# A change to a kernel

A Trainium2 kernel in raw Bass. Each change is traced through the code before it is run; then its result is given, and at the end why.

## The inputs

From the reference program:

~~~python
D_MODEL = 1024
BATCH = 1
SEQ = 512
DEPTH = 1
CHUNK = 64
QBLK = 128
N_HEADS_A = 4
HEAD_DIM_A = 64
V_DIM_A = 2 * HEAD_DIM_A
ATTN_WIDTH = N_HEADS_A * V_DIM_A
CONV_WIDTH = D_MODEL // 2
CONV_K = 31
N_REL_BUCKETS = 32
REL_MAX_DIST = 128
N_GROUPS = 8
EXPERTS_PER_GROUP = 8
N_EXPERTS = N_GROUPS * EXPERTS_PER_GROUP
TOP_K = 2
D_EXPERT = D_MODEL // 2
MOE_BLK = 128
EPS = 1e-6
Q_COLS = N_HEADS_A * 2 * HEAD_DIM_A
K_COLS = N_HEADS_A * 2 * HEAD_DIM_A
V_COLS = ATTN_WIDTH
GLU_COLS = 2 * CONV_WIDTH
GATE_COLS = 2 * D_MODEL
IN_COLS = Q_COLS + K_COLS + V_COLS + GLU_COLS + GATE_COLS
kernel_name = "hybrid_diffattn_conformer_hmoe_block"
_drawn_inputs = setup_inputs
def setup_inputs(seed: int = 0) -> dict:
    key = jax.random.key(seed)
    ks = jax.random.split(key, 26)
    def nrm(k, shape, scale):
        return jax.random.normal(k, shape, jnp.float32) * scale
    L, D = DEPTH, D_MODEL
    return {
        "x": nrm(ks[0], (BATCH, SEQ, D), 1.0),
        "w_in": nrm(ks[1], (L, D, IN_COLS), D ** -0.5),
        "lambda_q1": nrm(ks[2], (L, HEAD_DIM_A), 0.1),
        "lambda_k1": nrm(ks[3], (L, HEAD_DIM_A), 0.1),
        "lambda_q2": nrm(ks[4], (L, HEAD_DIM_A), 0.1),
        "lambda_k2": nrm(ks[5], (L, HEAD_DIM_A), 0.1),
        "g_subln": 1.0 + nrm(ks[6], (L, V_DIM_A), 0.02),
        "rel_bias": nrm(ks[7], (N_REL_BUCKETS, N_HEADS_A), 0.2),
        "w_attn_up": nrm(ks[8], (L, ATTN_WIDTH, D), ATTN_WIDTH ** -0.5),
        "w_dw": nrm(ks[9], (L, CONV_K, CONV_WIDTH), CONV_K ** -0.5),
        "b_dw": nrm(ks[10], (L, CONV_WIDTH), 0.02),
        "g_conv_ln": 1.0 + nrm(ks[11], (L, CONV_WIDTH), 0.02),
        "b_conv_ln": nrm(ks[12], (L, CONV_WIDTH), 0.02),
        "w_conv_pw2": nrm(ks[13], (L, CONV_WIDTH, D), CONV_WIDTH ** -0.5),
        "b_conv_pw2": nrm(ks[14], (L, D), 0.02),
        "w_out": nrm(ks[15], (L, D, D), D ** -0.5),
        "g_mix": 1.0 + nrm(ks[16], (L, D), 0.02),
        "g_ffn": 1.0 + nrm(ks[17], (L, D), 0.02),
        "w_router_group": nrm(ks[18], (L, D, N_GROUPS), D ** -0.5),
        "b_router_group": nrm(ks[19], (L, N_GROUPS), 0.01),
        "w_router_expert": nrm(ks[20], (L, D, N_EXPERTS), D ** -0.5),
        "b_router_expert": nrm(ks[21], (L, N_EXPERTS), 0.01),
        "w_exp_gate": nrm(ks[22], (L, N_EXPERTS, D, D_EXPERT), D ** -0.5),
        "w_exp_up": nrm(ks[23], (L, N_EXPERTS, D, D_EXPERT), D ** -0.5),
        "w_exp_down": nrm(ks[24], (L, N_EXPERTS, D_EXPERT, D), D_EXPERT ** -0.5),
        "g_final": 1.0 + nrm(ks[25], (D,), 0.02),
    }
def setup_inputs(seed=0):
    import zlib
    import numpy as np
    out = dict(_drawn_inputs(seed))
    spreads = {}
    factors = {'g_subln': 10.534,
     'g_conv_ln': 13.082,
     'b_conv_ln': 13.62,
     'b_conv_pw2': 10.194,
     'b_router_group': 25.118,
     'b_router_expert': 30.363,
     'g_final': 7.924,
     'lambda_k2': 2.728,
     'g_ffn': 5.582}
    for name, (base, spread) in spreads.items():
        noise = np.random.default_rng([zlib.crc32(name.encode()), seed]).standard_normal(out[name].shape)
        drawn = base * np.exp(spread * noise) if base else spread * noise
        out[name] = __import__('jax').numpy.asarray(drawn.astype(out[name].dtype))
    for name, factor in factors.items():
        out[name] = (out[name] * factor).astype(out[name].dtype)
    return out
~~~

## The kernel

This version passes the check below. Parts that the changes do not touch are left out, as marked.

~~~python
import math
from contextlib import ExitStack
import numpy as np
import concourse.bass as bass
from concourse import mybir
F32 = mybir.dt.float32
I32 = mybir.dt.int32
U32 = mybir.dt.uint32
ALU = mybir.AluOpType
ACT = mybir.ActivationFunctionType
X = mybir.AxisListType.X
P = 128
SEQ, D = 512, 1024
T = SEQ // P
KD = D // P
CHUNK = 64
HEADS, HD, VD = 4, 64, 128
CW = 512
KC = CW // P
TAPS = 31
BUCKETS, MAX_DIST = 32, 128
GROUPS, EPG = 8, 8
NE = GROUPS * EPG
DE = 512
BLK = 64
MAXB = 80
NW = 512
EPS = 1e-6
LAM_INIT = 0.8 - 0.6 * math.exp(0.0)
NEG = -3.0e38
FAR = 1.0e6
NBANK = 3
VEC_ROWS = [("g_mix", KD), ("b_pw2", KD), ("b_dw", KC), ("g_ln", KC), ("b_ln", KC), ("g_sub", 1)]
VEC, NVEC = {}, 0
# ... lines 35 to 37 left out
CONST = {}
# ... lines 39 to 43 left out
NCONST = _at
def constants():
    c = np.zeros((P, NCONST), np.float32)
    def put(name, value):
        a, w = CONST[name]
        value = np.asarray(value, np.float32)
        c[:value.shape[0], a:a + w] = value
    p = np.arange(P)[:, None]
    put("ident", np.eye(P))
    put("flip", np.eye(P)[::-1])
    put("before", p < np.arange(P)[None])
    put("ones", np.ones((P, P)))
    put("pos", np.tile(np.arange(BLK), (P, 1)))
    put("block", np.tile(np.arange(MAXB + 1), (P, 1)))
    put("lane8", np.tile(np.arange(EPG), (P, 1)))
    tk = np.arange(2 * T)[None]
    put("row", 2 * (2 * (P * (tk // 2) + p) + tk % 2) + 1)
    put("half", p // BLK - 1)
    put("mask", np.where(np.arange(P)[None] // CHUNK > p // CHUNK, NEG, 0.0))
    rel = np.arange(5 * P) - (SEQ - 1)
    n = np.abs(rel)
    exact = BUCKETS // 4
    nf = np.maximum(n, 1).astype(np.float32)
    large = exact + (np.log(nf / np.float32(exact)) / np.float32(math.log(MAX_DIST / exact))
                     * np.float32(exact)).astype(np.int32)
    bucket = np.where(rel > 0, BUCKETS // 2, 0) + np.where(n < exact, n, np.minimum(large, 2 * exact - 1))
    put("bucket", np.arange(BUCKETS)[:, None] == bucket[None])
    return c
def plan():
    tiles = [("vec", 0)]
    tiles += [("xT", c) for c in range(KD)]
    tiles += [("glu_b", m) for m in range(KC)] + [("strip", h) for h in range(HEADS)]
    tiles += [("glu_a", m) for m in range(KC)]
    tiles += [("q", m) for m in range(HEADS)] + [("k", m) for m in range(HEADS)]
    tiles += [("v", t) for t in range(T)]
    for m in range(2 * KD):
        tiles.append(("gate", m))
        if m == 5:
            tiles.append(("mean", 0))
        if m == 8:
            tiles.append(("var", 0))
    for m in range(KD):
        tiles += [("yc", m), ("ya", m)]
    for t in range(T):
        tiles += [("out", 2 * t), ("out", 2 * t + 1)]
    for t in range(T):
        tiles += [("hT", 2 * t), ("hT", 2 * t + 1)]
    return tiles
PLAN = plan()
AT = {key: n for n, key in enumerate(PLAN)}
CHUNKS = ["glu_b", "glu_a", "q", "k", "v", "g0", "g1", "g2", "g3", "pw2", "up", "o0", "o1"]
LAST_TILE = {"glu_b": ("glu_b", 3), "glu_a": ("glu_a", 3), "q": ("q", 3), "k": ("k", 3), "v": ("v", 3),
             "g0": ("gate", 3), "g1": ("gate", 7), "g2": ("gate", 11), "g3": ("gate", 15),
             "pw2": ("yc", KD - 1), "up": ("ya", KD - 1), "o0": ("out", 6), "o1": ("out", 7)}
NRING = 3
def block_kernel(nc, a, out):
    def ap(name):
        return a[name]
    y_dram = nc.dram_tensor("expert_rows", [4 * SEQ, D // 2], F32, kind="Internal").ap()
    bias_dram = nc.dram_tensor("bias_rows", [HEADS, 5 * P], F32, kind="Internal").ap()
    with ExitStack() as ctx:
        def sb(name, shape, dt=F32):
            return ctx.enter_context(nc.sbuf_tensor("sb_" + name, shape, dt))
        def ps(name, shape):
            return ctx.enter_context(nc.psum_tensor("ps_" + name, shape, F32))
        def sem(name):
            return ctx.enter_context(nc.semaphore(name))
        consts = sb("consts", [P, NCONST])
        x = sb("x", [P, T, D])
        hT = sb("hT", [P, KD, SEQ])
        ring = sb("ring", [P, NRING, KD, NW])
        moe_w = sb("moe_w", [P, 6, 4, DE])
        v_sb = sb("v_sb", [P, T, CW])
        scratch = sb("scratch", [P, 4096])
        pad = sb("pad", [P, KC, SEQ + TAPS - 1])
        conv = sb("conv", [P, KC, SEQ])
        strip = sb("strip", [P, HEADS, SEQ])
        g_ffn = sb("g_ffn", [P, D])
        small = sb("small", [P, 512])
        rows29 = sb("rows29", [NVEC, P])
        taps_row = sb("taps_row", [TAPS, CW])
        rb_sb = sb("rb_sb", [BUCKETS, HEADS])
        lam_in = sb("lam_in", [P, 4, HD])
        w_r = sb("w_r", [P, KD, GROUPS + NE])
        b_r = sb("b_r", [P, GROUPS + NE])
        vec = sb("vec", [P, NVEC])
        taps = sb("taps", [P, KC, TAPS])
        def const(name, rows=P):
            at, w = CONST[name]
            return consts[0:rows, at:at + w]
        ident = const("ident")
        dense = moe_w[:, :, :, :].rearrange("p a b c -> p (a b c)")
        gates = dense[:, 0:16 * SEQ].rearrange("p (m s) -> p m s", s=SEQ)
        qT = dense[:, 16 * SEQ:20 * SEQ].rearrange("p (m s) -> p m s", s=SEQ)
        kT = dense[:, 20 * SEQ:24 * SEQ].rearrange("p (m s) -> p m s", s=SEQ)
        xn = dense[:, 0:T * D].rearrange("p (t d) -> p t d", t=T)
        sig_b = scratch[:, 0:2048].rearrange("p (m s) -> p m s", s=SEQ)
        s_sb = scratch[:, 0:2048].rearrange("p (b m s) -> p b m s", b=2, m=2)
        a_sb = scratch[:, 2048:3072].rearrange("p (b s) -> p b s", b=2)
        aT = scratch[:, 3072:4096].rearrange("p (b s) -> p b s", b=2)
        oT = pad[:, :, 0:SEQ]
        h2 = hT[:, :, :].rearrange("p c s -> p (c s)").rearrange("p (t d) -> p t d", t=T)
        onehot2 = scratch[:, 0:512].rearrange("p (t k s) -> p t k s", t=T, k=2)
        onehot = scratch[:, 512:768].rearrange("p (t s) -> p t s", t=T)
        rows_sb = scratch[:, 768:1280]
        hTb = scratch[:, 1280:1792].rearrange("p (c s) -> p c s", s=P)
        sig = scratch[:, 1792:2048]
        gsig = scratch[:, 2048:2304]
        act = scratch[:, 2304:2560]
        actT = scratch[:, 2560:2816].rearrange("p (c s) -> p c s", s=P)
        y_sb = scratch[:, 2816:3840].rearrange("p (b s) -> p b s", b=2)
        g_fin = g_ffn
        def h2T(t):
            return dense[:, t * D:(t + 1) * D].rearrange("p (c s) -> p c s", s=P)
        spare = [[v_sb[:, :, :].rearrange("p t n -> p (t n)"), 0], [conv[:, :, :].rearrange("p t n -> p (t n)"), 0],
                 [strip[:, :, :].rearrange("p t n -> p (t n)"), 0]]
        def temp(*shape, rows=P):
            n = math.prod(shape)
            place = next(s for s in spare if s[1] + n <= 2048)
            view = place[0][0:rows, place[1]:place[1] + n]
            place[1] += n
            if len(shape) == 2:
                view = view.rearrange("p (a b) -> p a b", b=shape[1])
            if len(shape) == 3:
                view = view.rearrange("p (a b c) -> p a b c", b=shape[1], c=shape[2])
            if len(shape) == 4:
                view = view.rearrange("p (a b c d) -> p a b c d", b=shape[1], c=shape[2], d=shape[3])
            return view
        at_row, ge = temp(2 * T, P), temp(2 * T, MAXB + 1)
        in_block, at_pos = temp(2 * T, MAXB), temp(2 * T, BLK)
        hot_e, hot_sum = temp(2, T, NE), temp(T, NE)
        logits, sel, rank = temp(T, GROUPS + NE), temp(T, GROUPS, EPG), temp(T, NE)
        g_e, hot_g, hot_1, hot_2, le = (temp(T, EPG) for _ in range(5))
        gbest, code, m1, m2, d_e, gden, eden = (temp(T) for _ in range(7))
        eblk_b, table_m = temp(P, rows=NE), temp(MAXB, rows=NE)
        ecount, eblk, eend, ecmp = temp(1, rows=NE), temp(1, rows=NE), temp(1, rows=NE), temp(SEQ // BLK, rows=NE)
        first_slot, dest64, dblk, dpos = temp(NE), temp(2 * T), temp(2 * T), temp(2 * T)
        bank = [ps(f"proj{i}", [P, 512]) for i in range(NBANK)]
        ps_s = ps("scores", [P, 2, 512])
        ps_t = ps("aT", [P, 512])
        ps_o = ps("o", [P, 512])
        ps_oT = ps("oT", [P, P])
        ps_gu, ps_rows, ps_hTb = bank
        ps_actT = ps_t
        ps_y, ps_slots = ps_s[:, 0, :], ps_s[:, 1, :]
        in_const, in_small, in_bcast = sem("in_const"), sem("in_small"), sem("in_bcast")
        in_x = [sem(f"in_x{t}") for t in range(T)]
        in_ring = [sem(f"in_ring{i}") for i in range(NRING)]
        in_router = sem("in_router")
        bias_out, in_strip = sem("bias_out"), sem("in_strip")
        tile_done = sem("tile_done")
        bank_out = [sem(f"bank_out{i}") for i in range(NBANK)]
        link_v = sem("link_v")
        link_s = sem("link_s")
        x_sq, x_rms, xn_ready = sem("x_sq"), sem("x_rms"), sem("xn_ready")
        tick_set = sem("tick_set")
        eps_set, conv_step, var_step = sem("eps_set"), sem("conv_step"), sem("var_step")
        vec_ready = sem("vec_ready")
        rb_done, rb_ready = sem("rb_done"), sem("rb_ready")
        lam_sum, lam_exp = sem("lam_sum"), sem("lam_exp")
        pad_zero = sem("pad_zero")
        scores_done = sem("scores_done")
        max_ready, exp_ready = sem("max_ready"), sem("exp_ready")
        a_ready, aT_done, aT_ready = sem("a_ready"), sem("aT_done"), sem("aT_ready")
        o_done, o_sq, o_rms = sem("o_done"), sem("o_sq"), sem("o_rms")
        on_ready, oT_done, oT_ready = sem("on_ready"), sem("oT_done"), sem("oT_ready")
        xc_ready, sq_ready = sem("xc_ready"), sem("sq_ready")
        ln_std, ln_ready, u_ready = sem("ln_std"), sem("ln_ready"), sem("u_ready")
        gate_ready, merged = sem("gate_ready"), sem("merged")
        x2_sq, x2_rms = sem("x2_sq"), sem("x2_rms")
        h2_ready = sem("h2_ready")
        logits_done, g_exp_in, g_exp = sem("logits_done"), sem("g_exp_in"), sem("g_exp")
        e_exp_in, e_exp = sem("e_exp_in"), sem("e_exp")
        hot_ready, count_done = sem("hot_ready"), sem("count_done")
        nblk_ready, start_done = sem("nblk_ready"), sem("start_done")
        table_in, table_done, slots_in, slots_done = sem("table_in"), sem("table_done"), sem("slots_in"), sem("slots_done")
        in_w = [sem(f"in_w{i}") for i in range(6)]
        gu_used, down_used = sem("gu_used"), sem("down_used")
        hot_b, rows_done, rows_ready = sem("hot_b"), sem("rows_done"), sem("rows_ready")
        hTb_done, hTb_ready = sem("hTb_done"), sem("hTb_ready")
        sig_b_ready, act_ready = sem("sig_b_ready"), sem("act_ready")
        actT_done, actT_ready = sem("actT_done"), sem("actT_ready")
        y_ready, idx_ready, y_out = sem("y_ready"), sem("idx_ready"), sem("y_out")
        routed = sem("routed")
        loop_v = sem("loop_v")
        in_gfin, in_y = sem("in_gfin"), [sem(f"in_y{t}") for t in range(T)]
        z_ready, z_sq, z_rms, fin_ready, out_done = sem("z_ready"), sem("z_sq"), sem("z_rms"), sem("fin_ready"), sem("out_done")
        col = [0]
        def cols(n):
            col[0] += n
            assert col[0] <= 512
            return small[:, col[0] - n:col[0]]
        ssq, rms, rstd = cols(T), cols(T), cols(T)
        lam_dot, lam_e, neg_lam, gsub = cols(2), cols(2), cols(1), cols(1)
        nmax, esum, erec = cols(4), cols(4), cols(4)
        osq, orms, orstd = cols(2), cols(2), cols(2)
        ssq2, rms2, rstd2 = cols(T), cols(T), cols(T)
        ssq3, rms3, rstd3 = cols(T), cols(T), cols(T)
        wts = cols(2 * T)
        dest = cols(2 * T)
        small_i = sb("small_i", [P, MAXB], I32)
        count_i = sb("count_i", [1, 1], I32)
        slots = sb("slots", [P, MAXB])
        idx = sb("idx", [P, 2], U32)
        tick = sb("tick", [1, 1])
        onorm = sb("onorm", [P, 2, P])
        sq2 = sb("sq2", [P, 2, SEQ])
        ln = sb("ln", [P, SEQ])
        eps_col = small[:, 511:512]
        w_in = ap("w_in")[0].rearrange("(c p) n -> p c n", p=P)
        OQ, OK, OV, OG = 0, 512, 1024, 1536
        chunk_src = {
            "glu_b": w_in[:, :, OG + CW:OG + 2 * CW], "glu_a": w_in[:, :, OG:OG + CW],
            "q": w_in[:, :, OQ:OQ + NW], "k": w_in[:, :, OK:OK + NW], "v": w_in[:, :, OV:OV + NW],
        }
        for j in range(4):
            at = OG + 2 * CW + j * NW
            chunk_src[f"g{j}"] = w_in[:, :, at:at + NW]
        w_out = ap("w_out")[0].rearrange("(c p) n -> p c n", p=P)
        chunk_src["o0"], chunk_src["o1"] = w_out[:, :, 0:NW], w_out[:, :, NW:D]
        def chunk(name):
            i = CHUNKS.index(name) % NRING
            if name in ("up", "pw2"):
                return ring[:, i, :, :].rearrange("p (c h) n -> p c (h n)", c=KC)
            return ring[:, i, :, :]
        def chunk_ready(eng, name):
            n = CHUNKS.index(name)
            eng.wait_ge(in_ring[n % NRING], 16 * (n // NRING + 1))
        def tile_ready(eng, kind, m):
            eng.wait_ge(tile_done, AT[kind, m] + 1)
        def copied(kind, m):
            return bank_out[AT[kind, m] % NBANK]
        def tile_out(eng, kind, m):
            eng.wait_ge(copied(kind, m), AT[kind, m] // NBANK + 1)
        def bank_of(kind, m):
            return bank[AT[kind, m] % NBANK]
        STEPS = HEADS * T
        block = ctx.enter_context(nc.Block())
        @block.sync
        def _(sp):
            for t in range(T):
                sp.dma_start(x[:, t, :], ap("x")[0, t * P:(t + 1) * P, :]).then_inc(in_x[t], 16)
            for n, name in enumerate(CHUNKS):
                if n >= NRING:
                    tile_ready(sp, *LAST_TILE[CHUNKS[n - NRING]])
                if name in ("up", "pw2"):
                    src = ap("w_attn_up" if name == "up" else "w_conv_pw2")[0].rearrange("(c p) n -> p c n", p=P)
                    sp.dma_start(chunk(name), src).then_inc(in_ring[n % NRING], 16)
                else:
                    sp.dma_start(chunk(name), chunk_src[name]).then_inc(in_ring[n % NRING], 16)
                if name == "q":
                    sp.dma_start(g_ffn[:, :], ap("g_ffn")[0].partition_broadcast(P)).then_inc(in_router, 16)
                    sp.dma_start(b_r[:, 0:GROUPS], ap("b_router_group")[0].partition_broadcast(P)).then_inc(in_router, 16)
                    sp.dma_start(b_r[:, GROUPS:], ap("b_router_expert")[0].partition_broadcast(P)).then_inc(in_router, 16)
                    sp.dma_start(w_r[:, :, 0:GROUPS],
                                 ap("w_router_group")[0].rearrange("(p c) n -> p c n", c=KD)).then_inc(in_router, 16)
                    sp.dma_start(w_r[:, :, GROUPS:],
                                 ap("w_router_expert")[0].rearrange("(p c) n -> p c n", c=KD)).then_inc(in_router, 16)
            sp.wait_ge(routed, 1)
            sp.dma_start(g_fin[:, :], ap("g_final").partition_broadcast(P)).then_inc(in_gfin, 16)
            nblk = sp.value_load(count_i[0:1, 0:1], min_val=1, max_val=MAXB)
            wg = ap("w_exp_gate")[0].rearrange("e (p h c) f -> e h p c f", h=2, c=4)
            wu = ap("w_exp_up")[0].rearrange("e (p h c) f -> e h p c f", h=2, c=4)
            wd = ap("w_exp_down")[0].rearrange("e (h j p) n -> e h p j n", h=2, p=P)
            with sp.Fori(0, nblk) as b:
                e = sp.value_load(small_i[0:1, bass.ds(b, 1)], min_val=0, max_val=NE - 1)
                for half in range(2):
                    sp.wait_ge(routed, 1)
                    sp.wait_ge(gu_used, 2 * b)
                    for i, w in ((2 * half, wg), (2 * half + 1, wu)):
                        sp.dma_start(moe_w[:, i, :, :],
                                     w[bass.ds(e, 1), half].rearrange("e p c f -> (e p) c f")).then_inc(in_w[i], 16)
                for half in range(2):
                    sp.wait_ge(routed, 1)
                    sp.wait_ge(down_used, b)
                    sp.dma_start(moe_w[:, 4 + half, :, :].rearrange("p (j q) n -> p j (q n)", j=2),
                                 wd[bass.ds(e, 1), half].rearrange("e p j n -> (e p) j n")).then_inc(in_w[4 + half], 16)
            sp.wait_ge(y_out, 16 * nblk)
            for t in range(T):
                dst = dense[:, t * 2048:(t + 1) * 2048]
                sp.dma_start(dst, y_dram[4 * t * P:4 * (t + 1) * P, :].rearrange("(p r) n -> p (r n)", r=4))\
                    .then_inc(in_y[t], 16)
            for t in range(T):
                sp.wait_ge(fin_ready, t + 1)
                sp.dma_start(out[0, t * P:(t + 1) * P, :], x[:, t, :]).then_inc(out_done, 16)
            sp.wait_ge(out_done, 16 * T)
        @block.gpsimd
        def _(pool):
            pool.memset(pad[:, :, 0:TAPS - 1], 0.0).then_inc(pad_zero, 1)
            pool.memset(tick[:, :], 0.0).then_inc(tick_set, 1)
            pool.wait_ge(tick_set, 1)
            pool.wait_ge(rb_ready, 2)
            pool.dma_start(bias_dram, scratch[0:HEADS, 0:5 * P]).then_inc(bias_out, 16)
            pool.wait_ge(bias_out, 16)
            for h in range(HEADS):
                row = bias_dram[h, 0:SEQ]
                pool.dma_start(strip[:, h, :], bass.AP(tensor=row.tensor, offset=row.offset, ap=[[1, P], [1, SEQ]]))\
                    .then_inc(in_strip, 16)
            pool.wait_ge(routed, 1)
            nblk = pool.value_load(count_i[0:1, 0:1], min_val=1, max_val=MAXB)
            with pool.Fori(0, nblk) as b:
                pool.wait_ge(y_ready, b + 1)
                pool.indirect_dma_start(
                    out=y_dram, out_offset=bass.IndirectOffsetOnAxis(ap=idx[:, 0:1], axis=0),
                    in_=y_sb[:, 0, :], in_offset=None, bounds_check=4 * SEQ - 1, oob_is_err=False).then_inc(y_out, 16)
        @block.scalar
        def _(act_e):
            n_link = [0]
            def link(ins):
                n_link[0] += 1
                ins.then_inc(link_s, 1)
                act_e.wait_ge(link_s, n_link[0])
            act_e.dma_start(consts[:, :], ap("consts")).then_inc(in_const, 16)
            at = 0
            for name, rows in VEC_ROWS:
                src = {"g_mix": "g_mix", "b_pw2": "b_conv_pw2", "b_dw": "b_dw", "g_ln": "g_conv_ln",
                       "b_ln": "b_conv_ln", "g_sub": "g_subln"}[name]
                act_e.dma_start(rows29[at:at + rows, :], ap(src)[0].rearrange("(r p) -> r p", p=P)).then_inc(in_small, 16)
                at += rows
            act_e.dma_start(taps_row[:, :], ap("w_dw")[0]).then_inc(in_small, 16)
            act_e.dma_start(rb_sb[:, :], ap("rel_bias")).then_inc(in_small, 16)
            for j, name in enumerate(("lambda_q1", "lambda_k1", "lambda_q2", "lambda_k2")):
                act_e.dma_start(lam_in[:, j, :], ap(name)[0].partition_broadcast(P)).then_inc(in_bcast, 16)
            act_e.wait_ge(eps_set, 1)
            for t in range(T):
                act_e.wait_ge(in_x[t], 16)
                act_e.activation(xn[:, t, :], x[:, t, :], ACT.Square, scale=D ** -0.5,
                                 accum_out=ssq[:, t:t + 1]).then_inc(x_sq, 1)
            act_e.wait_ge(x_sq, T)
            act_e.activation(rms, ssq, ACT.Sqrt, bias=eps_col).then_inc(x_rms, 1)
            act_e.wait_ge(rb_done, 1)
            act_e.activation(scratch[0:HEADS, 0:512], ps_s[0:HEADS, 0, :], ACT.Copy).then_inc(rb_ready, 1)
            act_e.activation(scratch[0:HEADS, 512:640], ps_s[0:HEADS, 1, 0:P], ACT.Copy).then_inc(rb_ready, 1)
            act_e.wait_ge(vec_ready, 1)
            for c in range(0, KD, 2):
                tile_ready(act_e, "xT", c)
                act_e.activation(hT[:, c, :], bank_of("xT", c)[:, :], ACT.Copy,
                                 scale=vec[:, VEC["g_mix"] + c:VEC["g_mix"] + c + 1]).then_inc(copied("xT", c), 1)
            act_e.wait_ge(bias_out, 16)
            for m in range(KC):
                tile_ready(act_e, "glu_b", m)
                act_e.activation(sig_b[:, m, :], bank_of("glu_b", m)[:, :], ACT.Sigmoid).then_inc(copied("glu_b", m), 1)
            act_e.wait_ge(lam_sum, 2)
            act_e.activation(lam_e, lam_dot, ACT.Exp).then_inc(lam_exp, 1)
            for m in range(HEADS):
                tile_ready(act_e, "q", m)
                act_e.activation(qT[:, m, :], bank_of("q", m)[:, :], ACT.Copy, scale=HD ** -0.5)\
                    .then_inc(copied("q", m), 1)
            for m in range(HEADS):
                tile_ready(act_e, "k", m)
                act_e.activation(kT[:, m, :], bank_of("k", m)[:, :], ACT.Copy).then_inc(copied("k", m), 1)
            for t in range(T):
                tile_ready(act_e, "v", t)
                act_e.activation(v_sb[:, t, :], bank_of("v", t)[:, :], ACT.Copy).then_inc(copied("v", t), 1)
            def exps(s):
                act_e.wait_ge(max_ready, s + 1)
                n = P * (s % T + 1)
                for m in range(2):
                    j = 2 * (s % 2) + m
                    act_e.activation(s_sb[:, s % 2, m, 0:n], s_sb[:, s % 2, m, 0:n], ACT.Exp,
                                     bias=nmax[:, j:j + 1], accum_out=esum[:, j:j + 1]).then_inc(exp_ready, 1)
            def copy_aT(s):
                act_e.wait_ge(aT_done, s + 1)
                if s >= 2:
                    act_e.wait_ge(o_done, s - 1)
                n = P * (s % T + 1)
                act_e.activation(aT[:, s % 2, 0:n], ps_t[:, 0:n], ACT.Copy).then_inc(aT_ready, 1)
            def square_o(s):
                act_e.wait_ge(o_done, s + 1)
                if s >= 2:
                    act_e.wait_ge(oT_done, s - 1)
                    act_e.wait_ge(o_rms, s - 1)
                link(act_e.activation(onorm[:, s % 2, :], ps_o[:, 0:P], ACT.Square,
                                      scale=VD ** -0.5, accum_out=osq[:, s % 2:s % 2 + 1]))
                act_e.activation(orms[:, s % 2:s % 2 + 1], osq[:, s % 2:s % 2 + 1], ACT.Sqrt,
                                 bias=eps_col).then_inc(o_sq, 1)
            for s in range(STEPS + 2):
                if 1 <= s <= STEPS:
                    copy_aT(s - 1)
                if s < STEPS:
                    exps(s)
                    tile_ready(act_e, "gate", s)
                    act_e.activation(gates[:, s, :], bank_of("gate", s)[:, :], ACT.Copy).then_inc(copied("gate", s), 1)
                if s == 7:
                    for c in range(KC):
                        act_e.wait_ge(xc_ready, c + 1)
                        if c >= 2:
                            act_e.wait_ge(var_step, c - 1)
                        act_e.activation(sq2[:, c % 2, :], conv[:, c, :], ACT.Square, scale=CW ** -0.5)\
                            .then_inc(sq_ready, 1)
                if s == 9:
                    tile_ready(act_e, "var", 0)
                    act_e.activation(ln[:, :], bank_of("var", 0)[:, :], ACT.Sqrt, bias=eps_col)\
                        .then_inc(copied("var", 0), 1)
                if 1 <= s <= STEPS:
                    square_o(s - 1)
            for c in range(KC):
                act_e.wait_ge(ln_ready, c + 1)
                act_e.activation(conv[:, c, :], conv[:, c, :], ACT.Silu,
                                 scale=vec[:, VEC["g_ln"] + c:VEC["g_ln"] + c + 1],
                                 bias=vec[:, VEC["b_ln"] + c:VEC["b_ln"] + c + 1]).then_inc(u_ready, 1)
            for m in range(KD):
                for g in (m + KD, m):
                    tile_out(act_e, "gate", g)
                    act_e.activation(gates[:, g, :], gates[:, g, :], ACT.Sigmoid).then_inc(gate_ready, 1)
            for t in range(T):
                tile_out(act_e, "out", 2 * t)
                tile_out(act_e, "out", 2 * t + 1)
                act_e.activation(h2[:, t, :], x[:, t, :], ACT.Square, scale=D ** -0.5,
                                 accum_out=ssq2[:, t:t + 1]).then_inc(x2_sq, 1)
                act_e.wait_ge(x2_sq, t + 1)
                act_e.activation(rms2[:, t:t + 1], ssq2[:, t:t + 1], ACT.Sqrt, bias=eps_col).then_inc(x2_rms, 1)
            for t in range(T):
                tile_ready(act_e, "hT", 2 * t + 1)
                act_e.activation(h2T(t)[:, 4:8, :], bank_of("hT", 2 * t + 1)[:, :].rearrange("p (c s) -> p c s", s=P),
                                 ACT.Copy).then_inc(copied("hT", 2 * t + 1), 1)
            act_e.wait_ge(g_exp_in, 1)
            act_e.activation(g_e, g_e, ACT.Exp).then_inc(g_exp, 1)
            act_e.wait_ge(e_exp_in, 1)
            act_e.activation(d_e, d_e, ACT.Exp).then_inc(e_exp, 1)
            act_e.wait_ge(routed, 1)
            nblk = act_e.value_load(count_i[0:1, 0:1], min_val=1, max_val=MAXB)
            with act_e.Fori(0, nblk) as b:
                act_e.wait_ge(gu_used, 2 * b + 2)
                act_e.activation(sig, ps_gu[:, 0:256], ACT.Sigmoid).then_inc(sig_b_ready, 1)
                act_e.wait_ge(actT_done, b + 1)
                act_e.activation(actT, ps_actT[:, 0:256].rearrange("p (c s) -> p c s", s=P), ACT.Copy)\
                    .then_inc(actT_ready, 1)
                act_e.wait_ge(down_used, b + 1)
                act_e.wait_ge(y_out, 16 * b)
                act_e.wait_ge(idx_ready, b + 1)
                act_e.activation(y_sb[:, 0, :], ps_y, ACT.Copy).then_inc(y_ready, 1)
            for t in range(T):
                act_e.wait_ge(z_ready, t + 1)
                act_e.activation(h2[:, t, :], x[:, t, :], ACT.Square, scale=D ** -0.5,
                                 accum_out=ssq3[:, t:t + 1]).then_inc(z_sq, 1)
                act_e.wait_ge(z_sq, t + 1)
                act_e.activation(rms3[:, t:t + 1], ssq3[:, t:t + 1], ACT.Sqrt, bias=eps_col).then_inc(z_rms, 1)
        @block.vector
        def _(dve):
            n_link = [0]
            def link(ins):
                n_link[0] += 1
                ins.then_inc(link_v, 1)
                dve.wait_ge(link_v, n_link[0])
            dve.memset(small[:, 511:512], EPS).then_inc(eps_set, 1)
            tile_ready(dve, "vec", 0)
            link(dve.tensor_copy(vec[:, :], bank_of("vec", 0)[:, 0:NVEC]))
            dve.tensor_scalar(gsub, vec[:, VEC["g_sub"]:VEC["g_sub"] + 1], 1.0 - LAM_INIT, None, ALU.mult)\
                .then_inc(vec_ready, 1)
            dve.tensor_copy(taps[:, :, :], bank_of("vec", 0)[:, P:P + KC * 32].rearrange("p (c k) -> p c k", k=32)[:, :, 0:TAPS])\
                .then_inc(copied("vec", 0), 1)
            dve.wait_ge(x_rms, 1)
            link(dve.reciprocal(rstd, rms))
            for t in range(T):
                dve.tensor_scalar(xn[:, t, :], x[:, t, :], rstd[:, t:t + 1], None, ALU.mult).then_inc(xn_ready, 1)
            dve.wait_ge(in_bcast, 64)
            for j in range(2):
                dve.tensor_tensor_reduce(out=lam_in[:, 2 * j, :], in0=lam_in[:, 2 * j, :], in1=lam_in[:, 2 * j + 1, :],
                                         scale=1.0, scalar=0.0, op0=ALU.mult, op1=ALU.add,
                                         accum_out=lam_dot[:, j:j + 1]).then_inc(lam_sum, 1)
            for c in range(1, KD, 2):
                tile_ready(dve, "xT", c)
                dve.tensor_scalar(hT[:, c, :], bank_of("xT", c)[:, :], vec[:, VEC["g_mix"] + c:VEC["g_mix"] + c + 1],
                                  None, ALU.mult).then_inc(copied("xT", c), 1)
            for h in range(HEADS):
                tile_ready(dve, "strip", h)
                dst = bank_of("strip", h)
                link(dve.tensor_copy(strip[:, h, 0:3 * P], dst[:, 0:3 * P]))
                dve.tensor_tensor(strip[:, h, 3 * P:4 * P], dst[:, 3 * P:4 * P], const("mask"), ALU.add)\
                    .then_inc(copied("strip", h), 1)
            dve.wait_ge(pad_zero, 1)
            for m in range(KC):
                tile_ready(dve, "glu_a", m)
                tile_out(dve, "glu_b", m)
                dve.tensor_tensor(pad[:, m, TAPS - 1:], bank_of("glu_a", m)[:, :], sig_b[:, m, :], ALU.mult)\
                    .then_inc(copied("glu_a", m), 1)
            dve.wait_ge(lam_exp, 1)
            link(dve.tensor_tensor(neg_lam, lam_e[:, 1:2], lam_e[:, 0:1], ALU.subtract))
            link(dve.tensor_scalar(neg_lam, neg_lam, -LAM_INIT, None, ALU.add))
            for m in range(KC):
                tile_out(dve, "glu_a", m)
            for k in range(TAPS):
                for c in range(KC):
                    if k:
                        dve.wait_ge(conv_step, KC * (k - 1) + c + 1)
                        dve.scalar_tensor_tensor(out=conv[:, c, :], in0=pad[:, c, k:k + SEQ], scalar=taps[:, c, k:k + 1],
                                                 in1=conv[:, c, :], op0=ALU.mult, op1=ALU.add).then_inc(conv_step, 1)
                    else:
                        dve.tensor_scalar(conv[:, c, :], pad[:, c, 0:SEQ], taps[:, c, 0:1],
                                          vec[:, VEC["b_dw"] + c:VEC["b_dw"] + c + 1], ALU.mult, ALU.add)\
                            .then_inc(conv_step, 1)
            for h in range(HEADS):
                tile_out(dve, "strip", h)
            def add_bias(s):
                h, i = s // T, s % T
                n = P * (i + 1)
                dve.wait_ge(scores_done, s + 1)
                if s >= 2:
                    dve.wait_ge(a_ready, s - 1)
                link(dve.tensor_tensor(
                    s_sb[:, s % 2, :, 0:n], ps_s[:, :, 0:n],
                    strip[:, h, SEQ - n:SEQ].unsqueeze(1).to_broadcast([P, 2, n]), ALU.add))
                dve.tensor_reduce(nmax[:, 2 * (s % 2):2 * (s % 2) + 2], s_sb[:, s % 2, :, 0:n], X, ALU.max, negate=True)\
                    .then_inc(max_ready, 1)
            def combine(s):
                n = P * (s % T + 1)
                j = 2 * (s % 2)
                dve.wait_ge(exp_ready, 2 * s + 2)
                link(dve.reciprocal(erec[:, j:j + 2], esum[:, j:j + 2]))
                link(dve.tensor_tensor(erec[:, j + 1:j + 2], erec[:, j + 1:j + 2], neg_lam, ALU.mult))
                link(dve.tensor_scalar(s_sb[:, s % 2, 1, 0:n], s_sb[:, s % 2, 1, 0:n], erec[:, j + 1:j + 2], None, ALU.mult))
                if s >= 2:
                    dve.wait_ge(aT_done, s - 1)
                dve.scalar_tensor_tensor(out=a_sb[:, s % 2, 0:n], in0=s_sb[:, s % 2, 0, 0:n], scalar=erec[:, j:j + 1],
                                         in1=s_sb[:, s % 2, 1, 0:n], op0=ALU.mult, op1=ALU.add).then_inc(a_ready, 1)
            def norm_o(s):
                b = s % 2
                dve.wait_ge(o_sq, s + 1)
                link(dve.reciprocal(orstd[:, b:b + 1], orms[:, b:b + 1]))
                if s >= 2:
                    dve.wait_ge(oT_done, s - 1)
                dve.tensor_scalar(onorm[:, b, :], ps_o[:, 0:P], orstd[:, b:b + 1], None, ALU.mult)\
                    .then_inc(o_rms, 1)
            def copy_oT(s):
                h, i = s // T, s % T
                dve.wait_ge(oT_done, s + 1)
                dve.tensor_scalar(oT[:, h, i * P:(i + 1) * P], ps_oT[:, :], gsub, None, ALU.mult)\
                    .then_inc(oT_ready, 1)
# ... lines 573 to 623 left out
            NR = GROUPS + NE
# ... lines 625 to 627 left out
            def over(v, n):
                return v.unsqueeze(2).to_broadcast([P, v.shape[1], n])
            def first_max(values, best, code, hot):
                link(dve.tensor_reduce(best, values, X, ALU.max))
                link(dve.tensor_tensor(hot, values, over(best, EPG), ALU.is_equal))
                link(dve.tensor_scalar(hot, hot, -float(EPG), None, ALU.mult))
                link(dve.tensor_tensor(hot, hot, lane8, ALU.add))
                link(dve.tensor_reduce(code, hot, X, ALU.min))
                link(dve.tensor_tensor(hot, hot, over(code, EPG), ALU.is_equal))
# ... lines 637 to 698 left out
            def next_onehot(before, after):
                if before is not None:
                    dve.wait_ge(loop_v, before)
                dve.tensor_tensor(hot_k, over(dest, BLK), pos8, ALU.is_equal).then_inc(loop_v, 1)
                dve.wait_ge(loop_v, after)
                dve.tensor_scalar(dest, dest, -float(BLK), None, ALU.add).then_inc(loop_v, 1)
                dve.tensor_tensor(onehot, onehot2[:, :, 0, :], onehot2[:, :, 1, :], ALU.add).then_inc(hot_b, 1)
# ... lines 706 to 742 left out
        def _(pe):
            mm = pe.matmul
            def open_tile(kind, m):
                n = AT[kind, m]
                if n >= NBANK:
                    pe.wait_ge(bank_out[n % NBANK], n // NBANK)
                return bank[n % NBANK]
            def columns(kind, m, name, j, src):
                dst = open_tile(kind, m)
                w = chunk(name)
                k = src.shape[1]
                for c in range(k):
                    last = mm(dst[:, :], w[:, c, j * P:(j + 1) * P], src[:, c, :], start=c == 0, stop=c == k - 1)
                last.then_inc(tile_done, 1)
# ... lines 757 to 804 left out
            def transpose_a(s):
                pe.wait_ge(a_ready, s + 1)
                if s:
                    pe.wait_ge(aT_ready, s)
                for j in range(s % T + 1):
                    last = pe.transpose(ps_t[:, j * P:(j + 1) * P], a_sb[:, s % 2, j * P:(j + 1) * P], ident)
                last.then_inc(aT_done, 1)
            def products(s):
                h, i = s // T, s % T
                pe.wait_ge(aT_ready, s + 1)
                if s:
                    pe.wait_ge(o_rms, s)
                for j in range(i + 1):
                    tile_out(pe, "v", j)
                    last = mm(ps_o[:, 0:P], aT[:, s % 2, j * P:(j + 1) * P],
                              v_sb[:, j, h * VD:(h + 1) * VD], start=j == 0, stop=j == i)
                last.then_inc(o_done, 1)
            def transpose_o(s):
                pe.wait_ge(o_rms, s + 1)
                if s:
                    pe.wait_ge(oT_ready, s)
                pe.transpose(ps_oT[:, :], onorm[:, s % 2, :], ident).then_inc(oT_done, 1)
# ... lines 827 to 870 left out
            NR = GROUPS + NE
            def router(t):
                tile_out(pe, "hT", 2 * t)
                tile_out(pe, "hT", 2 * t + 1)
                for c in range(KD):
                    last = mm(ps_s[:, 0, t * NR:(t + 1) * NR], h2T(t)[:, c, :], w_r[:, c, :], start=c == 0, stop=c == KD - 1)
                if t == T - 1:
                    last.then_inc(logits_done, 1)
# ... lines 879 to 908 left out
            def gather():
                for g in range(2):
                    for t in range(T):
                        last = mm(ps_rows[g * BLK:(g + 1) * BLK, :], onehot[:, t, :], h2[:, t, g * NW:(g + 1) * NW],
                                  start=t == 0, stop=t == T - 1)
                last.then_inc(rows_done, 1)
            def transpose_rows():
                for c in range(4):
                    last = pe.transpose(ps_hTb[:, c * P:(c + 1) * P], rows_sb[:, c * P:(c + 1) * P], ident)
                last.then_inc(hTb_done, 1)
# ... lines 919 to 953 left out
_INS = ["x", "w_in", "lambda_q1", "lambda_k1", "lambda_q2", "lambda_k2", "g_subln", "rel_bias", "w_attn_up", "w_dw",
        "b_dw", "g_conv_ln", "b_conv_ln", "w_conv_pw2", "b_conv_pw2", "w_out", "g_mix", "g_ffn", "w_router_group",
        "b_router_group", "w_router_expert", "b_router_expert", "w_exp_gate", "w_exp_up", "w_exp_down", "g_final"]
def kernel(**inputs):
# ... lines 958 to 961 left out
    for name in _INS:
        v = np.ascontiguousarray(inputs[name])
        arrays[f"in_{name}"] = v
        a[name] = nc.dram_tensor(f"in_{name}", v.shape, mybir.dt.from_np(v.dtype), kind="ExternalInput").ap()
    arrays["in_consts"] = constants()
    a["consts"] = nc.dram_tensor("in_consts", (P, NCONST), F32, kind="ExternalInput").ap()
    out = nc.dram_tensor("out_0", (1, SEQ, D), F32, kind="ExternalOutput").ap()
# ... lines 969 to 972 left out
~~~

## The check

Each version is built for the chip and then run in the instruction-level simulator with its race detector on. The run must end, and the outputs must be finite and agree with the reference within bounds. A version can fail by a data race, a semaphore race, a deadlock, NaN or inf, wrong values, a read of memory that it has not written, or a refusal by the build. The simulator fills memory that was never written with NaN and refuses most reads of bytes that still belong to an earlier tile. The race detector takes semaphore waits and drains, with what follows from them, as order. Queue order serves between TensorE's matmuls and transposes, except in the row-tile case below; on another engine it does not order a compute instruction's write after an earlier compute instruction's read, whatever the distance. It also counts as data races, when nothing orders them, two engines on one PSUM bank and 32-partition quadrant, reads included; two matmuls from different row tiles of one tiling mode into one bank and quadrant; and two Pool instructions in which different Q7 cores both read or both write the same 16 partitions, the cores being counted from each operand's start partition. A wait on an engine's compute instruction covers its earlier compute instructions. Most reads of SBUF or PSUM bytes last written under another tensor's name are refused, padding included.

## Change 1, to the kernel above

~~~diff
--- before.py
+++ after.py
@@ -343,6 +343,7 @@
             nblk = pool.value_load(count_i[0:1, 0:1], min_val=1, max_val=MAXB)
             with pool.Fori(0, nblk) as b:
                 pool.wait_ge(y_ready, b + 1)
+                pool.tensor_tensor(tick[:, :], tick[:, :], tick[:, :], ALU.mult)
                 pool.indirect_dma_start(
                     out=y_dram, out_offset=bass.IndirectOffsetOnAxis(ap=idx[:, 0:1], axis=0),
                     in_=y_sb[:, 0, :], in_offset=None, bounds_check=4 * SEQ - 1, oob_is_err=False).then_inc(y_out, 16)
~~~

### Trace

1. The diff has one hunk, inside the GpSimd `pool.Fori(0, nblk)` loop. It adds `pool.tensor_tensor(tick[:, :], tick[:, :], tick[:, :], ALU.mult)` between `pool.wait_ge(y_ready, b + 1)` and the `indirect_dma_start`. It touches only `tick`, `sb("tick", [1, 1])`: fp32, SBUF, partition 0, 4 bytes, read twice and written once per trip. It carries no `then_inc`. No semaphore, PSUM bank, shape or index changes.

2. Is the operand legal? All three operands are SBUF fp32, start at partition 0 and have one shape. GpSimd has no PSUM access, and none is asked for. The Trainium skill, GPSIMD Engine Reference, describes `tensor_tensor` as an ordinary GpSimd instruction. No allocation is added, so no space sum is needed.

3. Who writes `tick` before the first read? `pool.memset(tick[:, :], 0.0).then_inc(tick_set, 1)` writes it under its own name, and `pool.wait_ge(tick_set, 1)` follows at once. The read on trip b = 0 is therefore ordered after the completed memset. The value is 0 × 0 = 0 on every trip: no NaN, and no unwritten byte is read.

4. Do other engines touch `tick`? None of the printed lines of sync, scalar or vector name it. The bodies of the vector and TensorE loops are left out, so any use there cannot be settled from the print.

5. Neighbours on the Pool queue within one trip. Before it stands a wait. After it stands the indirect DMA, which reads `idx[:, 0:1]` and `y_sb[:, 0, :]` and writes `y_dram`. None of these overlap `tick`. The wait on `y_ready` still precedes the DMA, so its data order is unchanged. The Q7 rule needs different cores on the same 16 partitions; every access to `tick` starts at partition 0, which is core 0, so that rule does not fire.

6. The loop by hand. `nblk` is at most `MAXB` = 80. With 512 tokens × 2 choices = 1024 rows and `BLK` = 64, at least 16 blocks are needed, so trips 0 and 1 both run.
Trip 0: wait `y_ready` ≥ 1; multiply M0 reads and writes `tick`; DMA 0 raises `y_out` to 16.
Trip 1: wait `y_ready` ≥ 2; M1 reads the bytes M0 wrote and overwrites the bytes M0 read and wrote.
Trip 7: wait `y_ready` ≥ 8; M7 follows M6 in the same way. The last trip repeats it against trip nblk − 2.
Question: what orders M1 after the completion of M0?

7. Queue order does not. Between compute instructions the check grants queue order only between TensorE's matmuls and transposes, except in the row-tile case, and on another engine it does not order a compute instruction's write after an earlier compute instruction's read. M1 writes `tick`, which M0 read. M0 increments no semaphore, and the loop holds no drain.

8. Does the chain through `y_ready` give the order? `y_ready` ≥ 2 comes from the ScalarE `act_e.activation(y_sb[:, 0, :], ps_y, ACT.Copy).then_inc(y_ready, 1)` on trip 1, which follows `act_e.wait_ge(y_out, 16 * b)` = 16. So M1 comes after the completion of DMA 0. DMA 0 was issued on the Pool queue after M0. The remaining question is whether the completion of DMA 0 implies the completion of M0.

9. The Trainium skill, DMA: Bandwidth & Descriptors, says the increments of a DMA are written by the SDMA engines after their data has landed. `y_out` thus reports the transfer, not the Pool datapath. The GPSIMD page also warns that completion of one Pool instruction gates only what waits on its semaphore and does not hold back the next Pool instruction. DMA 0 was issued with no wait on M0. The rule that a wait on an engine's compute instruction covers its earlier compute instructions applies to increments made by that engine's compute instructions. Reading it to cover a DMA's increment is the one way this could close, and issue order alone does not support that reading.

10. Any other Pool increment inside the loop? There is none: `pad_zero` and `tick_set` fire before it, and `bias_out`, `in_strip` and `y_out` are DMA semaphores. No wait anywhere is met by the completion of M0.

11. Deadlock and semaphore counts: no wait or increment is added or removed, and M waits on nothing. `y_out` still reaches 16 × nblk for `sp.wait_ge(y_out, 16 * nblk)`. The outputs do not depend on `tick` in the printed lines.

12. Weighing. Build, first read, values and counts all close. The pair M0/M1 on the 4 bytes of `tick` is a read-after-write and write-after-read with no semaphore or drain between them, present on every schedule at trip 1. The harmless value 0 does not matter to the detector. The doubt is whether the wait on `y_out` is credited with covering M0. The forecast is a data race on `tick` at the second trip.

Verdict before the run: it fails with a data race (chance of passing: 27 in 100).

### Result

The version failed with a data race.

~~~text
RaceCondition: Single-core race (core 0)
READ(sb_tick) without proper synchronization with prior op WRITE(sb_tick) which is Pool instruction #13, but this READ is only synchronized with Pool instructions through #6.
Prior Instruction I-189 :  PL TensorTensor wait:S[y_ready]>=R[Pool_tmp_186] out=[dt.float32@sb_tick_set:[[1, 1], [1, 1]]] in=[dt.float32@sb_tick_set:[[1, 1], [1, 1]], dt.float32@sb_tick_set:[[1, 1], [1, 1]]] op=AluOpType.mult 
Current Instruction I-189 :  PL TensorTensor wait:S[y_ready]>=R[Pool_tmp_186] out=[dt.float32@sb_tick_set:[[1, 1], [1, 1]]] in=[dt.float32@sb_tick_set:[[1, 1], [1, 1]], dt.float32@sb_tick_set:[[1, 1], [1, 1]]] op=AluOpType.mult 
~~~

## Trying a fix

Step 10 found it: no wait is met by the multiply's completion. The message's prior WRITE of sb_tick, Pool instruction #13, is an earlier trip's I-189; the current READ, again I-189, is synchronized only through #6. Each trip must wait for the preceding multiply; tick_set can count it.

~~~diff
--- before.py
+++ after.py
@@ -344,5 +344,6 @@
             with pool.Fori(0, nblk) as b:
                 pool.wait_ge(y_ready, b + 1)
-                pool.tensor_tensor(tick[:, :], tick[:, :], tick[:, :], ALU.mult)
+                pool.wait_ge(tick_set, b + 1)
+                pool.tensor_tensor(tick[:, :], tick[:, :], tick[:, :], ALU.mult).then_inc(tick_set, 1)
                 pool.indirect_dma_start(
                     out=y_dram, out_offset=bass.IndirectOffsetOnAxis(ap=idx[:, 0:1], axis=0),
~~~

The memset brings tick_set to 1, so trip 0 passes at once. Multiply b brings it to b + 2, exactly what trip b + 1 awaits, so the earlier read and write are both complete. Each increment follows the waits already passed on the same queue, and no wait depends on a later multiply, so neither a semaphore race nor a deadlock is expected. The remaining risk is a left-out use of tick_set or tick, or a fault hidden behind this one. Chance of passing: 93 in 100.

The patched version passed the check.

The run confirms that counting each multiply on `tick_set` and waiting for the preceding one closes the race, with no semaphore race or deadlock; the patched version was not run on a chip. It cures the fault with a real order and keeps the whole change. It gives up any overlap of a multiply, and of the DMA issued behind it, with the multiply of the preceding trip. The printed lines show no other place to mend.

## Why change 1 failed

The check's rule decides: between compute instructions, queue order serves only between TensorE's matmuls and transposes, except in the row-tile case. On the Pool queue it orders neither the reported read after the earlier write nor a write after an earlier read. A Pool compute instruction that writes the same bytes on every trip therefore needs a drain, or a wait on its own increment or on that of a later compute instruction of its engine, reached directly or through other waits. A wait on a later DMA's increments does not supply it. Before the change the printed lines held one access to `tick`, the memset, covered by `pool.wait_ge(tick_set, 1)`.

Only the checker objects: every write stores 0, and the Trainium skill, GPSIMD Engine Reference, limits its stale-read warning to different cores, while `tick` lies on core 0.

The trace in hindsight. Steps 7 to 10 hold, and the counts of steps 6 and 8 hold too. The result settles the doubt of steps 9 and 12: the wait on `y_out` does not cover the earlier multiply. Step 7 argued from the write-after-read, while the message reports the read-after-write; step 12 named both. Step 4 rested on left-out lines and said so. In the patched version the wait on `tick_set` orders each multiply after the last, which covers both hazards and the write-after-write.

To carry over. When a GpSimd instruction inside a loop writes the same bytes on every trip, check that the next trip's access is ordered after it by a drain, or by a wait, direct or through other waits, on its increment or on that of a later Pool compute instruction; the completion of a DMA issued after it on the same queue was not taken as covering it.
